# A change to a kernel

A Trainium2 kernel in Tile. Each change is traced through the code before it is run; then its result is given, and at the end why.

## The inputs

From the reference program:

~~~python
D_MODEL = 1024
BATCH = 1
SEQ = 256
DEPTH = 2
HEAD_DIM = 64
NSA_HEADS = 8
NSA_KV_GROUPS = 2
NSA_CMP_BLOCK = 32
NSA_CMP_STRIDE = 16
NSA_CMP_HIDDEN = 128
NSA_SEL_BLOCK = 64
NSA_TOP_N = 16
NSA_WINDOW = 512
MOBA_HEADS = 8
MOBA_BLOCK = 256
MOBA_TOP_K = 3
GLA_HEADS = 4
GLA_DK = D_MODEL // (2 * GLA_HEADS)
GLA_DV = D_MODEL // GLA_HEADS
GLA_GATE_RANK = 16
GLA_TAU = 16.0
GLA_CHUNK = 64
Q_BLOCK = 32
LN_EPS = 1e-5
DEEPNORM_ALPHA = (2.0 * DEPTH) ** 0.25
DEEPNORM_BETA = (8.0 * DEPTH) ** -0.25
NEG = -1e30
FORCE_BONUS = 1e4
NSA_W = NSA_HEADS * HEAD_DIM
NSA_KV_W = NSA_KV_GROUPS * HEAD_DIM
MOBA_W = MOBA_HEADS * HEAD_DIM
MIX_W = NSA_W + MOBA_W
EVEN_SPLITS = (NSA_W, 6 * NSA_KV_W, 3 * NSA_HEADS, NSA_W, MOBA_W, MOBA_W, MOBA_W, MOBA_W)
EVEN_IN = sum(EVEN_SPLITS)
ODD_SPLITS = (GLA_HEADS * GLA_DK, GLA_HEADS * GLA_DK, GLA_HEADS * GLA_DV, GLA_GATE_RANK, GLA_HEADS * GLA_DV)
ODD_IN = sum(ODD_SPLITS)
kernel_name = "nsa_moba_gla_deepnorm_hybrid"
def setup_inputs(seed: int = 0) -> dict:
    key = jax.random.key(seed)
    ks = jax.random.split(key, 16)
    NE = (DEPTH + 1) // 2
    NO = DEPTH // 2
    f32 = jnp.float32
    def nrm(k, shape, scale):
        return jax.random.normal(k, shape, f32) * scale
    L, hd, HID = NSA_CMP_BLOCK, HEAD_DIM, NSA_CMP_HIDDEN
    return {
        "x": jax.random.normal(ks[0], (BATCH, SEQ, D_MODEL), f32),
        "ev_w_in": nrm(ks[1], (NE, D_MODEL, EVEN_IN), D_MODEL ** -0.5),
        "ev_cmp_pos": nrm(ks[2], (NE, 2, L, hd), 0.02),
        "ev_cmp_w1": nrm(ks[3], (NE, 2, L * hd, HID), (L * hd) ** -0.5),
        "ev_cmp_b1": nrm(ks[4], (NE, 2, HID), 0.01),
        "ev_cmp_w2": nrm(ks[5], (NE, 2, HID, hd), HID ** -0.5),
        "ev_w_out": nrm(ks[6], (NE, MIX_W, D_MODEL), DEEPNORM_BETA * MIX_W ** -0.5),
        "ev_ln_g": 1.0 + nrm(ks[7], (NE, D_MODEL), 0.01),
        "ev_ln_b": nrm(ks[8], (NE, D_MODEL), 0.01),
        "od_w_in": nrm(ks[9], (NO, D_MODEL, ODD_IN), D_MODEL ** -0.5),
        "od_gate_w2": nrm(ks[10], (NO, GLA_GATE_RANK, GLA_HEADS * GLA_DK), GLA_GATE_RANK ** -0.5),
        "od_gate_b": nrm(ks[11], (NO, GLA_HEADS * GLA_DK), 0.1),
        "od_gn_g": 1.0 + nrm(ks[12], (NO, GLA_HEADS * GLA_DV), 0.01),
        "od_w_out": nrm(ks[13], (NO, GLA_HEADS * GLA_DV, D_MODEL), DEEPNORM_BETA * (GLA_HEADS * GLA_DV) ** -0.5),
        "od_ln_g": 1.0 + nrm(ks[14], (NO, D_MODEL), 0.01),
        "od_ln_b": nrm(ks[15], (NO, D_MODEL), 0.01),
    }
def setup_inputs(seed=0):
    import zlib
    import numpy as np
    out = dict(_drawn_inputs(seed))
    spreads = {}
    factors = {'ev_cmp_pos': 31.076,
     'ev_cmp_b1': 60.023,
     'ev_ln_g': 15.048,
     'ev_ln_b': 33.942,
     'od_gate_w2': 2.695,
     'od_gate_b': 6.244,
     'od_gn_g': 200.0,
     'od_ln_g': 189.898,
     'od_ln_b': 189.284}
    for name, (base, spread) in spreads.items():
        noise = np.random.default_rng([zlib.crc32(name.encode()), seed]).standard_normal(out[name].shape)
        drawn = base * np.exp(spread * noise) if base else spread * noise
        out[name] = __import__('jax').numpy.asarray(drawn.astype(out[name].dtype))
    for name, factor in factors.items():
        out[name] = (out[name] * factor).astype(out[name].dtype)
    return out
~~~

## The kernel

This version passes the check below. Parts that the changes do not touch are left out, as marked.

~~~python
from contextlib import ExitStack
import concourse.bass as bass
import concourse.tile as tile
from concourse import mybir
from concourse.masks import make_identity
F32 = mybir.dt.float32
F32R = mybir.dt.float32r
BF16 = mybir.dt.bfloat16
I8 = mybir.dt.int8
AF = mybir.ActivationFunctionType
ALU = mybir.AluOpType
AX = mybir.AxisListType
P = 128
D = 1024
S = 256
KC = D // P
NC = S // P
HD = 64
NH = 8
# ... lines 20 to 29 stand in the diff
BANKS = {'d': 3, 's': 2, 't': 2, 'o': 1}
ALPHA = 4.0 ** 0.25
EPS = 1e-5
TAU = 16.0
GH = 4
DV = 256
BIG = 1e30
def build(tc, I, out):
    nc = tc.nc
    V = nc.vector
    A = nc.scalar
    G = nc.gpsimd
    T = nc.tensor
    ENG = {"V": V, "G": G}
    uid = [0]
    def nm(s):
        uid[0] += 1
        return f"{s}_{uid[0]}"
    with ExitStack() as ctx:
        def pool(name, bufs=1, stack=ctx, **kw):
            return stack.enter_context(tc.tile_pool(name=name, bufs=bufs, **kw))
        cp = pool("cp")
# ... lines 52 to 55 left out
        def bank(tag):
            return ps.tile([P, 512], F32, tag=tag, bufs=BANKS[tag], name=nm(tag))
        def split_psum(hi, lo, src):
            A.copy(hi, src)
            V.tensor_sub(lo, src, hi.bitcast(F32))
        def cols(w, *parts):
            def pieces(half):
                out = []
                off = 0
                for c0, n in parts:
                    out.append((lambda r, o=off, n=n: r[:, :, o:o + n], w[:, 4 * half:4 * half + 4, c0:c0 + n]))
                    off += n
                return out
            return pieces
# ... lines 70 to 73 left out
        def add_w(pieces, n, paired=False, fine=False):
            plan.append((pieces, n, paired, fine))
            return len(plan) - 1
# ... lines 77 to 110 left out
        def weights(i, ahead=2):
            top = min(2 * len(plan), 2 * i + 2 + ahead)
            while len(loaded) < top:
                while len(raws) < min(2 * len(plan), len(loaded) + 5):
                    raws.append(load_w(*divmod(len(raws), 2)))
                loaded.append(split_w(*divmod(len(loaded), 2), raws[len(loaded)]))
            return loaded[2 * i:2 * i + 2]
# ... lines 118 to 120 left out
        def denseB(o, w, i, xt):
            xh, xl = xt
            s = slice(i * P, (i + 1) * P)
            terms = []
            for k in range(KC):
                wh, wl = (t[:, k % KH_, s] for t in w[k // KH_])
                terms += [(wh, xh[:, k]), (wh, xl[:, k]), (wl, xh[:, k])]
            products(o, terms)
        def denseA(o, w, c, xt):
            s = slice(c * P, (c + 1) * P)
            terms = []
            for k in range(KC):
                wh, wl = (t[:, k % KH_] for t in w[k // KH_])
                xh, xl = (t[:, k, s] for t in xt)
                terms += [(xh, wh), (xh, wl), (xl, wh)]
            products(o, terms)
# ... lines 137 to 139 left out
        def transpose_rows(src, c, xt, hs_=(0, 1), tag="t"):
            for h in hs_:
                pt = bank(tag)
# ... lines 143 to 149 left out
        def load_x(q, t, h, n):
            xd = I["x"][0].rearrange("(c p) d -> p c d", p=P)
            for c in range(NC):
                q.dma_start(t[c][:, h * n:(h + 1) * n], xd[:, c, h * n:(h + 1) * n])
        idle = cp.tile([P, 512], BF16, tag="lng", name="idle")
# ... lines 155 to 162 left out
        def new_x():
            return [cp.tile([P, D], F32, tag=f"x{c}", name=nm("x")) for c in range(NC)]
        x = new_x()
        load_x(nc.sync, x, 0, D // 2)
        ident = cp.tile([P, P], F32, name="ident")
# ... lines 168 to 171 left out
        lnb = {}
        def load_ln(which):
            for n in ("g", "b"):
                t = cp.tile([P, D], F32, tag="ln" + n, name=nm("ln" + n))
                nc.sync.dma_start(t, I[f"{which}_ln_{n}"].broadcast_to([P, D]))
                lnb[which, n] = t
        class LayerNorm:
            def __init__(self, xv, c, which):
                self.x, self.c, self.w = xv[c], c, which
                self.st = cp.tile([P, 4, 6], F32, tag="lnst", bufs=2, name=nm("lnst"))
# ... lines 182 to 186 left out
            def finish(self, dst):
# ... lines 188 to 193 left out
                if dst is None:
# ... lines 195 to 198 left out
                    G.tensor_tensor(x[:, sl], x[:, sl], b[:, sl], ALU.add)
                    for sl in qs[:3]:
                        V.scalar_tensor_tensor(x[:, sl], x[:, sl], mv[:, 0:1], g[:, sl], ALU.subtract, ALU.mult)
                        V.scalar_tensor_tensor(x[:, sl], x[:, sl], rs[:, 0:1], b[:, sl], ALU.mult, ALU.add)
                    return
                V.tensor_scalar(rs[:, 1:2], mv[:, 0:1], -1.0, None, ALU.mult)
                for sl in qs[:2]:
                    A.activation(x[:, sl], x[:, sl], AF.Identity, bias=rs[:, 1:2])
                    G.tensor_tensor(x[:, sl], x[:, sl], g[:, sl], ALU.mult)
                for sl in qs[2:]:
                    V.scalar_tensor_tensor(x[:, sl], x[:, sl], mv[:, 0:1], g[:, sl], ALU.subtract, ALU.mult)
                for sl in qs[2:] + qs[:2]:
                    V.scalar_tensor_tensor(x[:, sl], x[:, sl], rs[:, 0:1], b[:, sl], ALU.mult, ALU.add)
                    nc.sync.dma_start(dst[:, self.c, sl], x[:, sl])
        We = I["ev_w_in"][0].rearrange("(k p) n -> p k n", p=P)
        Wo = I["ev_w_out"][0]
        WoN = Wo[0:512].rearrange("(g t d) n -> g d t n", g=2, t=4)
        WoM = Wo[512:1024].rearrange("(k p) n -> p k n", p=P)
# ... lines 217 to 229 stand in the diff
            elif kind == "z":
                i_mix[step] = add_w(cols(We, (3352 + 256 * (j - 2), 256)), 256)
        i_eo = []
        for j in range(4):
            cs = slice(256 * j, 256 * j + 256)
            i_eo.append(add_w(lambda half, cs=cs: [(lambda r: r, WoM[:, :, cs])] if half else
                              [(lambda r, g=g: r[g * HD:(g + 1) * HD], WoN[g][:, :, cs]) for g in range(2)], 256))
        vt = lambda j: add_w(cols(Wd, (1024 + 260 * j, 260)), 260)
        i_gv = {j: vt(j) for j in (3, 0, 1)}
        i_gq, i_gk = [], []
        for j in range(2):
            i_gq.append(add_w(cols(Wd, (256 * j, 256)), 256))
            i_gk.append(add_w(cols(Wd, (512 + 256 * j, 256)), 256))
        i_gv[2] = vt(2)
        i_gz = [add_w(cols(Wd, (2064 + 256 * j, 256)), 256) for j in range(4)]
        i_oo = [add_w(cols(WoO, (256 * j, 256)), 256) for j in range(4)]
        raws.append(load_w(0, 0))
        load_x(nc.sync, x, 1, D // 2)
# ... lines 248 to 255 stand in the diff
        G.iota(distc, pattern=[[P, NC], [-16, 16]], base=-31, channel_multiplier=1,
               allow_small_or_imprecise_dtypes=True)
        ahead = cm.tile([P, S], F32, tag="kT2_1", name="ahead")
        b8 = ep.tile([P, NH, S], BF16, name="b8")
        V.tensor_scalar(ahead, dist, 0.0, 8.0 * BIG, ALU.min, ALU.mult)
        V.scalar_tensor_tensor(dist, dist, -4.0, ahead, ALU.mult, ALU.add)
        for h in range(NH):
            V.tensor_scalar(b8[:, h], dist, 2.0 ** -h, None, ALU.mult)
        aheadc = cm.tile([P, NC, 16], F32, name="aheadc")
        bc8 = ep.tile([P, NC, 4, 2, 16], F32, name="bc8")
        seen = ep.tile([P, NC], F32, name="seen")
        V.tensor_scalar(seen, distc[:, :, 0], 0.0, None, ALU.is_ge)
        V.tensor_scalar(aheadc, distc, 0.0, 8.0 * BIG, ALU.min, ALU.mult)
        V.scalar_tensor_tensor(distc, distc, -4.0, aheadc, ALU.mult, ALU.add)
        for t in range(4):
            for g in range(2):
                G.tensor_scalar(bc8[:, :, t, g, :], distc, 2.0 ** -(4 * g + t), None, ALU.mult)
        xt = new_xt()
        with tc.manual_schedule(engines={nc.tensor.engine, nc.scalar.engine, nc.vector.engine}):
# ... lines 275 to 285 left out
            loaded.append(split_w(0, 0, raws[0]))
            warm(1)
            for c in range(NC):
                if c == 1:
                    first((0, 1), False)
                transpose_rows(x[c], c, xt, (1,), "s")
            loaded.append(split_w(0, 1, raws[1]))
            first((0, 1), True)
            for k in range(2, KC, 2):
                first((k, k + 1), False)
                first((k, k + 1), True)
        halves = (slice(0, HD), slice(HD, P))
        def products2(outs, terms):
            for n, (a, b) in enumerate(terms):
                for g, o in enumerate(outs):
                    T.matmul(o, a[halves[g]], b[halves[g]], start=(n == 0), stop=(n == len(terms) - 1))
        KH = ep.tile([P, 2, S], F32R, name="KH")
        KL = ep.tile([P, 2, S], F32R, name="KL")
# ... lines 304 to 318 stand in the diff
        nc.sync.dma_start(rows[32:34, :], I["ev_cmp_b1"][0])
        nc.sync.dma_start(rows[34:42, :], I["od_gn_g"][0].rearrange("(a p) -> a p", p=P))
# ... lines 321 to 341 stand in the diff
                for r in range(2):
                    A.copy(kT2[r * HD:(r + 1) * HD, g, :], pv[g * HD:(g + 1) * HD, r, :])
            s = cm.tile([P, 16, 2, 16], F32, name=f"st{k}")
            G.memset(s[:, :, :, NCMP:], 0.0)
            pos = cst[:, 16 * k:16 * k + 16]
            for g in range(2):
                for u in range(2):
                    src = kT2[:, g, 8 * u:8 * u + 120].rearrange("p (n m) -> p m n", m=8)
# ... lines 350 to 470 stand in the diff
                    vs = slice(b * P + g * HD, b * P + (g + 1) * HD)
                    T.matmul(po[g * HD:(g + 1) * HD, P:S], Vn[:, 1, vs], pts[g][:, 2, b, :], start=False, stop=False,
                             tile_position=(0, g * HD), skip_group_check=True)
            for b in range(2):
                for g in range(2):
                    vs = slice(b * P + g * HD, b * P + (g + 1) * HD)
# ... lines 477 to 510 stand in the diff
        osb = {}
        def keep_o(k, po):
# ... lines 513 to 549 stand in the diff
        def level_mask(li):
            m = cp.tile([P, P], F32, tag="mask", name=nm("mask"))
            mc = cp.tile([P, 32], F32, tag="maskc", name=nm("maskc"))
            if li == 6:
                V.tensor_reduce(diag, ident.rearrange("p (a n) -> p n a", n=32), AX.X, ALU.add)
                return
            tc.keep_in_program_order(G.memset(m, 1.0))
            if li == 5:
                v = m.rearrange("p (n s) -> p n s", s=32)
                G.affine_select(v, v, [[-32, 4], [0, 32]], ALU.is_ge, 0.0, base=0, channel_multiplier=1)
                G.affine_select(m, m, [[1, P]], ALU.is_gt, 0.0, base=0, channel_multiplier=-1)
                G.affine_select(v, v, [[32, 4], [0, 32]], ALU.is_ge, 0.0, base=31, channel_multiplier=-1)
                V.tensor_reduce(mc, m.rearrange("p (a n) -> p n a", n=32), AX.X, ALU.add)
                V.tensor_copy(upper, mc)
                return
            s = 1 << li
            n = P // (2 * s)
            for q in range(2):
                v = m.rearrange("p (n two s) -> p n two s", two=2, s=s)[:, :, 1 - q, :]
                G.affine_select(v, v, [[-2 * s, n], [0, s]], ALU.is_ge, 0.0, base=-s * q, channel_multiplier=1)
# ... lines 570 to 591 stand in the diff
            pd = bank("d")
            denseA(pd[:, :256], w, c, mt)
            ln.piece(pd[:, :256], slice(256 * j, 256 * j + 256))
        def out_proj(i_w, mt, which, dst, after):
            lns = [LayerNorm(x, c, which) for c in range(NC)]
            ws = []
            for j in range(4):
                ws.append(weights(i_w[j], AHEAD_O[j]))
                out_piece(lns[0], ws[j], j, 0, mt)
                if j == 0:
                    out_piece(lns[1], ws[j], j, 1, mt)
            lns[0].finish(dst)
# ... lines 604 to 606 left out
            lns[1].finish(dst)
            after(1)
        out_proj(i_eo, mx, "ev", None, lambda c: transpose_rows(x[c], c, x1t))
        op = pool("op", reuse_waits="tile")
        ob = pool("ob", 2, reuse_waits="tile")
# ... lines 612 to 619 left out
        gwh = ob.tile([P, 512], F32R, tag="mb", name="gwh")
        gwl = ob.tile([P, 512], F32R, tag="mb", name="gwl")
# ... lines 622 to 626 left out
        def v_tile(j, c, ahead):
            pd = bank("d")
# ... lines 629 to 633 left out
        with tc.high_priority():
            pt = bank("t")
# ... lines 636 to 664 left out
                t = cp.tile([P, D], F32, tag="lng" if i == 1 else "lnb", name=nm("dd"))
# ... lines 666 to 694 left out
        def level(s, dd):
# ... lines 696 to 698 left out
            mb_ = ob.tile([P, GH, P], F32, tag="mb", name=nm("mb"))
# ... lines 700 to 714 left out
            if s <= 16:
                for h in range(GH):
                    for j in range(4):
                        js = slice(32 * j, 32 * j + 32)
                        T.matmul(pa[js, 32 * h:32 * h + 32], ma[:, h, js], mb_[:, h, js], start=True, stop=True,
                                 tile_position=(0, 32 * j))
                li = s.bit_length() - 1
# ... lines 722 to 725 left out
            for h in range(GH):
# ... lines 727 to 729 left out
                for a in (0, 64):
                    rows, other = slice(a, a + 64), (64 - a if s == 64 else a)
                    cols_ = slice(other, other + 64)
                    T.matmul(pv[rows, h, cols_], ma[:, h, rows], mb_[:, h, cols_], start=True, stop=True,
                             tile_position=(0, a))
# ... lines 735 to 745 left out
        for j in range(2):
            for i in range(2):
                pd = bank("d")
                denseB(pd[:, :S], weights(i_gq[j]), i, x1t)
                A.activation(gq[:, 2 * j + i], pd[:, :S], AF.Copy, scale=float(P) ** -0.5)
            for i in range(2):
                pd = bank("d")
# ... lines 753 to 755 left out
        for c in range(NC):
            for h in range(GH):
                for j in range(4):
                    js = slice(32 * j, 32 * j + 32)
                    cs = slice(c * P + 32 * j, c * P + 32 * j + 32)
                    o = (c * GH + h) * 32
                    T.matmul(pa[js, o:o + 32], gk[:, h, cs], gq[:, h, cs], start=True, stop=True,
                             tile_position=(0, 32 * j))
# ... lines 764 to 768 left out
        for i, s in enumerate(steps):
# ... lines 770 to 772 left out
            if s == 32:
                pt = bank("t")
# ... lines 775 to 791 left out
        for c in range(NC):
            po = [bank("o"), bank("s")] if c == 0 else [bank("s"), bank("o")]
            outs = [po[h // 2][:, (h % 2) * DV:(h % 2 + 1) * DV] for h in range(GH)]
            for h, o in enumerate(outs):
                vs = slice(h * DV, (h + 1) * DV)
# ... lines 797 to 808 left out
        for j in range(4):
            js = slice(256 * j, 256 * j + 256)
            for c in range(NC):
                pd = bank("d")
                denseA(pd[:, :256], weights(i_gz[j]), c, x1t)
                th = ob.tile([P, 256], F32, tag="tho", bufs=4, name=nm("tho"))
                A.activation(th, pd[:, :256], AF.Tanh, scale=0.5)
                V.scalar_tensor_tensor(th, th, 1.0, pd[:, :256], ALU.add, ALU.mult)
                V.tensor_tensor(gon[:, c, js], gon[:, c, js], th, ALU.mult)
                pt = bank("t")
                ts_ = slice(c * P, (c + 1) * P)
                ks = (2 * j, 2 * j + 1)
                for i, k in enumerate(ks):
                    T.transpose(pt[:, i * P:(i + 1) * P], gon[:, c, k * P:(k + 1) * P], ident)
                for i, k in enumerate(ks):
                    A.activation(m2t[0][:, k, ts_], pt[:, i * P:(i + 1) * P], AF.Copy, scale=gnh[:, k:k + 1])
                for i, k in enumerate(ks):
                    V.scalar_tensor_tensor(m2t[1][:, k, ts_], pt[:, i * P:(i + 1) * P], gnh[:, k:k + 1],
                                           m2t[0][:, k, ts_].bitcast(F32), ALU.mult, ALU.subtract)
        load_ln("od")
        outd = out[0].rearrange("(c p) d -> p c d", p=P)
        out_proj(i_oo, m2t, "od", outd, lambda c: None)
_INS = ["x", "ev_w_in", "ev_cmp_pos", "ev_cmp_w1", "ev_cmp_b1", "ev_cmp_w2", "ev_w_out", "ev_ln_g", "ev_ln_b",
        "od_w_in", "od_gate_w2", "od_gate_b", "od_gn_g", "od_w_out", "od_ln_g", "od_ln_b"]
def kernel(**inputs):
# ... lines 834 to 840 stand in the diff
        arrays[name] = a
        I[name] = nc.dram_tensor(name, a.shape, mybir.dt.from_np(a.dtype), kind="ExternalInput").ap()
    out = nc.dram_tensor("out", (1, S, D), F32, kind="ExternalOutput").ap()
    with tile.TileContext(nc, schedule_with_timeline_sim=True) as tc:
        build(tc, I, out)
    r = run_bass_kernel_spmd(nc, [arrays], core_ids=[0])
    return r.results[0]["out"]
~~~

## The check

Each version is built for the chip and then run in the instruction-level simulator with its race detector on. The run must end, and the outputs must be finite and agree with the reference within bounds. A version can fail by a data race, a semaphore race, a deadlock, NaN or inf, wrong values, a read of memory that it has not written, or a refusal by the build. The simulator fills memory that was never written with NaN and refuses most reads of bytes that still belong to an earlier tile. Tile gives a tile its slot at its first write; tiles of one tag take their slots in the order in which the code first writes them, while other ready work may be reordered; a deadlock over slots is found when the kernel is built.

## Change 1, to the kernel above

~~~diff
--- before.py
+++ after.py
@@ -20,10 +20,13 @@
 NCMP = 15
 WMAX = 280
 AHEAD_O = (2, 2, 1, 5)
-SEQ = 'n0 v0 k0 n1 q0 v1 p1 p0 n2 k1 q1 z0 n3 p2 p3 z1 z2 z3'
-X_AT = 16
+SEQ = """Q0.0 Q0.1 C0.0 N0a C0.1 N0b V0.0 w V0.1 h N0c Q1.0 N0d g Q1.1 N1a v0.0 s N1b v0.1 t k0.0 N1c k0.1 N1d u N2a
+q0.0 N0e N2b q0.1 N1e M0a v1.0 N2c M1a v1.1 N2d k1.0 M0c N3a k1.1 M1c N2e N3b q1.0 M0e q1.1 M1e M2a z0.0 N3c M3a
+z0.1 N3d z1.0 M2c N3e z1.1 M3c z2.0 M2e z2.1 M3e z3.0 z3.1"""
+W1_AT = "Q0.0"
+LN_AT = "v0.0"
+X_AT = "z3.1"
 MK_BUFS = 2
-TH_OWN = 1
 LO_ON = ("VVVV VVVG VVVG VGGG VGGG VGVV VVVG VVVG VVGG VVVV VVVG VGVG VVVG VVGG VVGG VVVV VVVG VVVG "
          "VGVG VGGG VVVG VVVG VGGG VVGG VGGG VGVV VGVG VVVV VVVG VVVG VVVV VVVG VVVV VVVG VGGG").split()
 LEVEL_ON = "G--G VVVG GVVV GVVG GVGG VVVG GVGG VVVV".split()
@@ -217,13 +220,18 @@
         Wd = I["od_w_in"][0].rearrange("(k p) n -> p k n", p=P)
         WoO = I["od_w_out"][0].rearrange("(k p) n -> p k n", p=P)
         i_k = add_w(cols(We, (768, 128), (1024, 128)), 256, fine=True)
-        i_q = [add_w(cols(We, (128 * j, 128), (256 + 128 * j, 128)), 256, True) for j in range(2)]
-        i_cmp = add_w(cols(We, (512, 256)), 256)
-        i_v = add_w(cols(We, (896, 128), (1152, 152)), 280)
         i_mix = {}
         for step in SEQ.split():
-            kind, j = step[0], int(step[1])
-            if kind in "qkv":
+            if step[-2:] != ".0":
+                continue
+            kind, j, step = step[0], int(step[1]), step[:2]
+            if kind == "Q":
+                i_mix[step] = add_w(cols(We, (128 * j, 128), (256 + 128 * j, 128)), 256, True)
+            elif kind == "C":
+                i_mix[step] = add_w(cols(We, (512, 256)), 256)
+            elif kind == "V":
+                i_mix[step] = add_w(cols(We, (896, 128), (1152, 152)), 280)
+            elif kind in "qkv":
                 i_mix[step] = add_w(cols(We, ({"q": 1816, "k": 2328, "v": 2840}[kind] + 256 * j, 256)), 256)
             elif kind == "z" and j < 2:
                 i_mix[step] = add_w(cols(We, (1304 + 128 * j, 128), (1560 + 128 * j, 128)), 256, True)
@@ -248,8 +256,8 @@
         raws.append(load_w(0, 1))
         ev = ExitStack()
         ep = pool("ep", stack=ev, reuse_waits="tile")
-        cm_stack = ExitStack()
-        cm = pool("cm", stack=cm_stack)
+        cm = pool("cm", stack=ev)
+        eb = pool("eb", 2, stack=ev, reuse_waits="tile")
         dist = cm.tile([P, S], F32, tag="kT2_0", name="dist")
         G.iota(dist, pattern=[[-1, S]], base=P, channel_multiplier=1, allow_small_or_imprecise_dtypes=True)
         distc = cm.tile([P, NC, 16], F32, name="distc")
@@ -304,15 +312,6 @@
         weights(i_k)
         for i, pd in enumerate(pks):
             split_psum(KH[:, i], KL[:, i], pd[:, :S])
-        Q = []
-        for j in range(2):
-            for i in range(2):
-                pd = bank("d")
-                denseB(pd[:, :S], weights(i_q[j]), i, xt)
-                q = [ep.tile([P, S], F32R, name=f"Q{n}{2 * j + i}") for n in "hl"]
-                split_psum(*q, pd[:, :S])
-                Q.append(q)
-        weights(i_cmp)
         rows = cp.tile([42, P], F32, name="rows")
         for k in range(2):
             nc.sync.dma_start(rows[16 * k:16 * k + 16, :], I["ev_cmp_pos"][0, k].rearrange("(m r) d -> m (r d)", r=2))
@@ -321,21 +320,32 @@
         w2 = cm.tile([P, 2, 2, HD], F32, name="w2")
         for k in range(2):
             nc.sync.dma_start(w2[:, :, k, :], I["ev_cmp_w2"][0].rearrange("k h d -> h k d"))
-        w1 = []
+        w1 = {}
         for k in range(2):
-            t = cm.tile([P, 16, P], F32, name=f"w1_{k}")
-            nc.sync.dma_start(t, I["ev_cmp_w1"][0, k].rearrange("(m p) h -> p m h", p=P))
-            w1.append(t)
+            for u in range(2):
+                t = cp.tile([P, 8, P], F32, tag=("x0", "x1", "lng", "lnb")[2 * k + u], name=f"w1_{k}{u}")
+                w1[k, u] = t
+        def load_w1():
+            for (k, u), t in w1.items():
+                nc.sync.dma_start(t, I["ev_cmp_w1"][0, k].rearrange("(m p) h -> p m h", p=P)[:, 8 * u:8 * u + 8])
         cst = cp.tile([P, 42], F32, name="cst")
-        pt = bank("t")
-        T.transpose(pt[:, :42], rows, ident[:42, :42])
-        V.tensor_copy(cst, pt[:, :42])
         b1h = cm.tile([P, 2], F32, name="b1h")
-        V.tensor_scalar(b1h, cst[:, 32:34], 0.5, None, ALU.mult)
+        Q = []
+        def queries(j, i):
+            pd = bank("d")
+            denseB(pd[:, :S], weights(i_mix[f"Q{j}"]), i, xt)
+            q = [ep.tile([P, S], F32R, name=f"Q{n}{2 * j + i}") for n in "hl"]
+            split_psum(*q, pd[:, :S])
+            Q.append(q)
         st = []
-        for k in range(2):
+        def cmp_rows(j, k):
             pd = bank("d")
-            denseB(pd[:, :S], weights(i_cmp), k, xt)
+            denseB(pd[:, :S], weights(i_mix["C0"]), k, xt)
+            if k == 0:
+                pt = bank("t")
+                T.transpose(pt[:, :42], rows, ident[:42, :42])
+                V.tensor_copy(cst, pt[:, :42])
+                V.tensor_scalar(b1h, cst[:, 32:34], 0.5, None, ALU.mult)
             kT2 = cm.tile([P, 2, P], F32, tag=f"kT2_{k}", name=f"kT2_{k}")
             pv = pd[:, :S].rearrange("p (u r) -> p r u", r=2)
             for g in range(2):
@@ -350,121 +360,145 @@
                     V.tensor_tensor(s[:, 8 * u:8 * u + 8, g, :NCMP], src,
                                     pos[:, 8 * u:8 * u + 8, None].to_broadcast([P, 8, NCMP]), ALU.add)
             st.append(s)
-        pc = bank("t")
-        for m in range(16):
+        cmp, pairs = {}, {}
+        def cmp_w():
+            pc = bank("t")
+            for m in range(16):
+                for k in range(2):
+                    j = 2 * k + m % 2
+                    T.matmul(pc[32 * j:32 * j + 32, :P], st[k][:, m].rearrange("p g n -> p (g n)"),
+                             w1[k, m // 8][:, m % 8], start=(m < 2), stop=(m >= 14), tile_position=(0, 32 * j))
+            cmp["part"] = part = cm.tile([P, P], F32, name="part")
+            V.tensor_copy(part, pc[:, :P])
+            cmp["fold"] = fold = cm.tile([P, 2, 32], F32, name="fold")
+            iv = ident.rearrange("p (k r n) -> p k r n", k=2, r=2)
+            G.tensor_tensor(fold, iv[:, :, 0, :], iv[:, :, 1, :], ALU.add)
+        def cmp_h():
+            ph = bank("t")
+            T.matmul(ph[:, :64], cmp["part"], cmp["fold"].rearrange("p k n -> p (k n)"), start=True, stop=True)
+            cmp["hid"] = hid = cm.tile([P, 2, 32], F32, name="hid")
+            hth = cm.tile([P, 2, 32], F32, tag="kT2_0", name="hth")
+            hu = cm.tile([P, 2, 32], F32, name="hu")
             for k in range(2):
-                j = 2 * k + m % 2
-                T.matmul(pc[32 * j:32 * j + 32, :P], st[k][:, m].rearrange("p g n -> p (g n)"), w1[k][:, m],
-                         start=(m < 2), stop=(m >= 14), tile_position=(0, 32 * j))
-        part = cm.tile([P, P], F32, name="part")
-        V.tensor_copy(part, pc[:, :P])
-        fold = cm.tile([P, 2, 32], F32, name="fold")
-        iv = ident.rearrange("p (k r n) -> p k r n", k=2, r=2)
-        G.tensor_tensor(fold, iv[:, :, 0, :], iv[:, :, 1, :], ALU.add)
-        ph = bank("t")
-        T.matmul(ph[:, :64], part, fold.rearrange("p k n -> p (k n)"), start=True, stop=True)
-        hid = cm.tile([P, 2, 32], F32, name="hid")
-        hth = cm.tile([P, 2, 32], F32, tag="kT2_0", name="hth")
-        hu = cm.tile([P, 2, 32], F32, name="hu")
-        for k in range(2):
-            A.activation(hth[:, k], ph[:, 32 * k:32 * k + 32], AF.Tanh, bias=b1h[:, k:k + 1], scale=0.5)
-            V.tensor_scalar(hu[:, k], ph[:, 32 * k:32 * k + 32], cst[:, 32 + k:33 + k], None, ALU.add)
-        V.scalar_tensor_tensor(hid, hth, 1.0, hu, ALU.add, ALU.mult)
-        pk = bank("t")
-        T.matmul(pk[:, :32], w2[:, 0].rearrange("p a d -> p (a d)"), hid[:, 0], start=True, stop=True)
-        kcf = ep.tile([P, 2, 16], F32, name="kcf")
-        G.memset(kcf, 0.0)
-        for g in range(2):
-            V.tensor_scalar(kcf[halves[g], g], pk[halves[g], 16 * g:16 * g + 16], 0.5, None, ALU.mult)
-        mb = cm.tile([P, NH], F32, name="mb")
-        V.tensor_reduce(mb, ident.rearrange("p (a n) -> p a n", n=16), AX.X, ALU.add)
-        V.tensor_scalar(mb, mb, 0.5, None, ALU.mult)
-        hrep = cm.tile([P, 4, 32], F32, name="hrep")
-        V.tensor_copy(hrep, hid[:, 1:2, :].to_broadcast([P, 4, 32]))
-        pvv = bank("t")
-        T.matmul(pvv[:, :HD], hrep.rearrange("p a n -> p (a n)"), w2[:, 1, 0], start=True, stop=True)
-        vblk = ep.tile([P, NH, HD], F32, name="vblk")
-        V.tensor_tensor(vblk, pvv[:, None, :HD].to_broadcast([P, NH, HD]), mb[:, :, None].to_broadcast([P, NH, HD]),
-                        ALU.mult)
-        cm_stack.close()
-        eb = pool("eb", 2, stack=ev, reuse_waits="tile")
+                A.activation(hth[:, k], ph[:, 32 * k:32 * k + 32], AF.Tanh, bias=b1h[:, k:k + 1], scale=0.5)
+                V.tensor_scalar(hu[:, k], ph[:, 32 * k:32 * k + 32], cst[:, 32 + k:33 + k], None, ALU.add)
+            V.scalar_tensor_tensor(hid, hth, 1.0, hu, ALU.add, ALU.mult)
+            cmp["hrep"] = hrep = cm.tile([P, 4, 32], F32, name="hrep")
+            V.tensor_copy(hrep, hid[:, 1:2, :].to_broadcast([P, 4, 32]))
+        def cmp_g():
+            pk = bank("t")
+            T.matmul(pk[:, :32], w2[:, 0].rearrange("p a d -> p (a d)"), cmp["hid"][:, 0], start=True, stop=True)
+            kcf = cmp["kcf"] = ep.tile([P, 2, 16], F32, name="kcf")
+            G.memset(kcf, 0.0)
+            for g in range(2):
+                V.tensor_scalar(kcf[halves[g], g], pk[halves[g], 16 * g:16 * g + 16], 0.5, None, ALU.mult)
+            mb = cm.tile([P, NH], F32, name="mb")
+            V.tensor_reduce(mb, ident.rearrange("p (a n) -> p a n", n=16), AX.X, ALU.add)
+            V.tensor_scalar(mb, mb, 0.5, None, ALU.mult)
+            pvv = bank("t")
+            T.matmul(pvv[:, :HD], cmp["hrep"].rearrange("p a n -> p (a n)"), w2[:, 1, 0], start=True, stop=True)
+            vblk = cmp["vblk"] = ep.tile([P, NH, HD], F32, name="vblk")
+            V.tensor_tensor(vblk, pvv[:, None, :HD].to_broadcast([P, NH, HD]),
+                            mb[:, :, None].to_broadcast([P, NH, HD]), ALU.mult)
         Vn = ep.tile([P, NC, 256], F32, name="Vn")
         sig = ep.tile([P, NC, NH, 3], F32, name="sig")
-        for c in range(NC):
+        def values(j, c):
             pd = bank("d")
-            denseA(pd[:, :280], weights(i_v), c, xt)
+            denseA(pd[:, :280], weights(i_mix["V0"]), c, xt)
             V.tensor_copy(Vn[:, c], pd[:, :256])
             A.activation(sig[:, c], pd[:, 256:280].rearrange("p (h b) -> p h b", b=3), AF.Exp, scale=-1.0)
-        V.tensor_scalar(sig, sig, 1.0, None, ALU.add)
-        V.reciprocal(sig, sig)
-        psT = bank("t")
-        for n in range(2):
-            for t in range(4):
-                T.matmul(psT[32 * t:32 * t + 32, :S], kcf.rearrange("p g n -> p (g n)"),
-                         Q[t][n].bitcast(F32), start=(n == 0), stop=(n == 1), tile_position=(0, 32 * t))
-        scT = eb.tile([P, S], F32, tag="ng", name="scT")
-        A.copy(scT, psT[:, :S])
-        pss = bank("s")
-        for c in range(NC):
-            T.transpose(pss[:, c * P:(c + 1) * P], scT[:, c * P:(c + 1) * P], ident)
-        pcT = ep.tile([P, NC, P], F32, name="pcT")
-        sc = ep.tile([P, 16, 16], F32, name="sc")
-        V.tensor_tensor(sc, pss[:, :256].rearrange("p (a n) -> p a n", n=16),
-                        bc8.rearrange("p c t g n -> p (c t g) n"), ALU.add)
-        scm = ep.tile([P, 16], F32, name="scm")
-        V.tensor_reduce(scm, sc, AX.X, ALU.max)
-        V.tensor_tensor(sc, sc, scm[:, :, None].to_broadcast([P, 16, 16]), ALU.subtract)
-        A.activation(sc, sc, AF.Exp, scale=0.125)
-        scl = ep.tile([P, 16], F32, name="scl")
-        V.tensor_reduce(scl, sc, AX.X, ALU.add)
-        V.reciprocal(scl, scl)
-        for c in range(NC):
-            V.scalar_tensor_tensor(scl[:, 8 * c:8 * c + 8].rearrange("p (t g) -> p t g", g=2),
-                                   scl[:, 8 * c:8 * c + 8].rearrange("p (t g) -> p t g", g=2), seen[:, c:c + 1],
-                                   sig[:, c].rearrange("p (g t) b -> p t g b", g=2)[:, :, :, 0], ALU.mult, ALU.mult)
-        V.tensor_tensor(sc, sc, scl[:, :, None].to_broadcast([P, 16, 16]), ALU.mult)
-        pt = bank("t")
-        for c in range(NC):
-            T.transpose(pt[:, c * P:(c + 1) * P], sc[:, 8 * c:8 * c + 8, :].rearrange("p a n -> p (a n)"), ident)
-        V.tensor_copy(pcT, pt[:, :256].rearrange("p (c q) -> p c q", c=2))
-        def exps(pS, c, h, sm):
-            nb, w = pS.shape[1], P * (c + 1)
-            ng = eb.tile([P, 2, S], F32, tag="ng", name=nm("ng"))
-            pr = eb.tile([P, 2, S], F32, tag="pr", bufs=3, name=nm("pr"))
-            for b in range(nb):
-                V.tensor_tensor_reduce(ng[:, b, :w], pS[:, b], b8[:, h, S - w:], -0.125, 3e38, ALU.add, ALU.min,
-                                       sm[:, 0, b:b + 1])
-                A.activation(pr[:, b, :w], ng[:, b, :w], AF.Exp, bias=sm[:, 0, b:b + 1], scale=-1.0,
-                             accum_out=sm[:, 1, b:b + 1])
-            return pr
-        def sums():
-            return eb.tile([P, 2, 3, 2], F32, tag="sm", bufs=4, name=nm("sm"))
-        def nsa_pair(t):
-            pts = [eb.tile([P, 3, 2, P], F32, tag="PT", bufs=3, name=nm("PT")) for g in range(2)]
+            if c == 1:
+                V.tensor_scalar(sig, sig, 1.0, None, ALU.add)
+                V.reciprocal(sig, sig)
+                cmp["sig"] = sig
+                for key in [k for k in pairs if k[0] == "n"]:
+                    nsa_scale(*key[1:])
+        def cmp_s():
+            psT = bank("t")
+            for n in range(2):
+                for t in range(4):
+                    T.matmul(psT[32 * t:32 * t + 32, :S], cmp["kcf"].rearrange("p g n -> p (g n)"),
+                             Q[t][n].bitcast(F32), start=(n == 0), stop=(n == 1), tile_position=(0, 32 * t))
+            cmp["scT"] = scT = eb.tile([P, S], F32, tag="ng", bufs=4, name="scT")
+            A.copy(scT, psT[:, :S])
+        def cmp_t():
+            pss = bank("t")
             for c in range(NC):
-                w = P * (c + 1)
-                pS = [bank("s")[:, :2 * w].rearrange("p (b k) -> p b k", b=2) for g in range(2)]
-                qh, ql = (q[:, c * P:(c + 1) * P] for q in Q[t])
-                kh, kl = (k[:, :, :w] for k in (KH, KL))
-                products2(pS, [(qh, kh), (ql, kh), (qh, kl)])
-                sm = sums()
-                prs = [exps(pS[g], c, 4 * g + t, sm[:, g]) for g in range(2)]
-                V.reciprocal(sm[:, :, 2], sm[:, :, 1])
-                V.tensor_tensor(sm[:, :, 2], sm[:, :, 2], sig[:, c].rearrange("p (g t) b -> p t g b", g=2)[:, t, :, 1:3],
-                                ALU.mult)
-                for g, pr in enumerate(prs):
+                T.transpose(pss[:, c * P:(c + 1) * P], cmp["scT"][:, c * P:(c + 1) * P], ident)
+            sc = cmp["sc"] = ep.tile([P, 16, 16], F32, name="sc")
+            V.tensor_tensor(sc, pss[:, :256].rearrange("p (a n) -> p a n", n=16),
+                            bc8.rearrange("p c t g n -> p (c t g) n"), ALU.add)
+            scm = ep.tile([P, 16], F32, name="scm")
+            V.tensor_reduce(scm, sc, AX.X, ALU.max)
+            V.tensor_tensor(sc, sc, scm[:, :, None].to_broadcast([P, 16, 16]), ALU.subtract)
+            A.activation(sc, sc, AF.Exp, scale=0.125)
+            scl = ep.tile([P, 16], F32, name="scl")
+            V.tensor_reduce(scl, sc, AX.X, ALU.add)
+            V.reciprocal(scl, scl)
+            for c in range(NC):
+                cs = scl[:, 8 * c:8 * c + 8].rearrange("p (t g) -> p t g", g=2)
+                V.scalar_tensor_tensor(cs, cs, seen[:, c:c + 1],
+                                       sig[:, c].rearrange("p (g t) b -> p t g b", g=2)[:, :, :, 0], ALU.mult, ALU.mult)
+            V.tensor_tensor(sc, sc, scl[:, :, None].to_broadcast([P, 16, 16]), ALU.mult)
+        def cmp_u():
+            pt = bank("t")
+            for c in range(NC):
+                T.transpose(pt[:, c * P:(c + 1) * P], cmp["sc"][:, 8 * c:8 * c + 8, :].rearrange("p a n -> p (a n)"),
+                            ident)
+            pcT = cmp["pcT"] = ep.tile([P, NC, P], F32, name="pcT")
+            V.tensor_copy(pcT, pt[:, :256].rearrange("p (c q) -> p c q", c=2))
+        def exps(pS, pr, h, sm):
+            w = pS.shape[1]
+            ng = eb.tile([P, S], F32, tag="ng", bufs=4, name=nm("ng"))
+            V.tensor_tensor_reduce(ng[:, :w], pS, b8[:, h, S - w:], -0.125, 3e38, ALU.add, ALU.min, sm[:, 0:1])
+            A.activation(pr, ng[:, :w], AF.Exp, bias=sm[:, 0:1], scale=-1.0, accum_out=sm[:, 1:2])
+        def new_pr():
+            return eb.tile([P, 2, S], F32, tag="pr", bufs=6, name=nm("pr"))
+        def new_sm():
+            return eb.tile([P, 2, 2, 3], F32, tag="sm", bufs=8, name=nm("sm"))
+        def nsa_scores(t, c):
+            w = P * (c + 1)
+            pS = [bank("s")[:, :2 * w].rearrange("p (b k) -> p b k", b=2) for g in range(2)]
+            qh, ql = (q[:, c * P:(c + 1) * P] for q in Q[t])
+            kh, kl = (k[:, :, :w] for k in (KH, KL))
+            products2(pS, [(qh, kh), (ql, kh), (qh, kl)])
+            sm = new_sm()
+            prs = [new_pr() for g in range(2)]
+            for g in range(2):
+                for b in range(2):
+                    exps(pS[g][:, b], prs[g][:, b, :w], 4 * g + t, sm[:, g, b])
+            pairs["n", t, c] = prs, sm
+            if "sig" in cmp:
+                nsa_scale(t, c)
+        def nsa_scale(t, c):
+            w = P * (c + 1)
+            prs, sm = pairs["n", t, c]
+            V.reciprocal(sm[:, :, :, 2], sm[:, :, :, 1])
+            V.tensor_tensor(sm[:, :, :, 2], sm[:, :, :, 2],
+                            sig[:, c].rearrange("p (g t) b -> p t g b", g=2)[:, t, :, 1:3], ALU.mult)
+            for g in range(2):
+                for b in range(2):
+                    V.tensor_scalar(prs[g][:, b, :w], prs[g][:, b, :w], sm[:, g, b, 2:3], None, ALU.mult)
+        def new_pt():
+            return [eb.tile([P, 3, 2, P], F32, tag="PT", bufs=4, name=nm("PT")) for g in range(2)]
+        def nsa_transposes(t, c):
+            if ("N", t) not in pairs:
+                pairs["N", t] = new_pt()
+            for g, pr in enumerate(pairs["n", t, c][0]):
+                pt = bank("t")
+                for kc in range(c + 1):
                     for b in range(2):
-                        V.tensor_scalar(pr[:, b, :w], pr[:, b, :w], sm[:, g, 2, b:b + 1], None, ALU.mult)
-                    pt = bank("t")
-                    for kc in range(c + 1):
-                        for b in range(2):
-                            o = (2 * kc + b) * P
-                            T.transpose(pt[:, o:o + P], pr[:, b, kc * P:(kc + 1) * P], ident)
-                    dst = pts[g][:, 0] if c == 0 else pts[g][:, 1:3].rearrange("p a b q -> p (a b) q")
-                    A.copy(dst, pt[:, :2 * w].rearrange("p (a q) -> p a q", q=P))
+                        o = (2 * kc + b) * P
+                        T.transpose(pt[:, o:o + P], pr[:, b, kc * P:(kc + 1) * P], ident)
+                PT = pairs["N", t][g]
+                dst = PT[:, 0] if c == 0 else PT[:, 1:3].rearrange("p a b q -> p (a b) q")
+                A.copy(dst, pt[:, :2 * P * (c + 1)].rearrange("p (a q) -> p a q", q=P))
+        def nsa_outputs(t):
+            pts = pairs["N", t]
             po = bank("o")
             for g in range(2):
-                T.matmul(po[g * HD:(g + 1) * HD, :S], vblk[:, 2 * t + g, :], pcT.rearrange("p c q -> p (c q)"),
+                T.matmul(po[g * HD:(g + 1) * HD, :S], cmp["vblk"][:, 2 * t + g, :],
+                         cmp["pcT"].rearrange("p c q -> p (c q)"),
                          start=True, stop=False, tile_position=(0, g * HD), skip_group_check=True)
             for b in range(2):
                 for g in range(2):
@@ -477,34 +511,42 @@
                     T.matmul(po[g * HD:(g + 1) * HD, :S], Vn[:, 0, vs], pts[g][:, 0:2, b, :], start=False,
                              stop=(b == 1), tile_position=(0, g * HD), skip_group_check=True)
             keep_o(t, po)
-        def moba_pair(t):
-            pts = []
+        def moba_scores(t):
             pS = [bank("s") for g in range(2)]
-            for c in range(NC):
+            for c in reversed(range(NC)):
                 o, w = P * c, P * (c + 1)
                 qh, ql = (q[:, c * P:(c + 1) * P] for q in mQ[t])
                 kh, kl = (k[:, :w] for k in mK[t])
                 products2([p[:, o:o + w] for p in pS], [(qh, kh), (ql, kh), (qh, kl)])
-            sm = [sums() for c in range(NC)]
+            sm = new_sm()
+            prs = [new_pr() for g in range(2)]
             for g in range(2):
-                PT = eb.tile([P, 3, 2, P], F32, tag="PT", bufs=3, name=nm("PTm"))[:, :, 0, :]
+                for c in range(NC):
+                    o, w = P * c, P * (c + 1)
+                    exps(pS[g][:, o:o + w], prs[g][:, c, :w], 2 * t + g, sm[:, g, c])
+            V.reciprocal(sm[:, :, :, 2], sm[:, :, :, 1])
+            for g in range(2):
+                for c in range(NC):
+                    w = P * (c + 1)
+                    V.tensor_scalar(prs[g][:, c, :w], prs[g][:, c, :w], sm[:, g, c, 2:3], None, ALU.mult)
+            pairs["m", t] = prs
+        def moba_transposes(t):
+            pairs["M", t] = new_pt()
+            for g, pr in enumerate(pairs["m", t]):
                 pt = bank("t")
                 for c in range(NC):
-                    w = P * (c + 1)
-                    pr = exps(pS[g][:, P * c:P * c + w].rearrange("p (b k) -> p b k", b=1), c, 2 * t + g, sm[c][:, g])
-                    V.reciprocal(sm[c][:, g, 2, :1], sm[c][:, g, 1, :1])
-                    V.tensor_scalar(pr[:, 0, :w], pr[:, 0, :w], sm[c][:, g, 2, :1], None, ALU.mult)
                     for kc in range(c + 1):
                         o = (c + kc) * P
-                        T.transpose(pt[:, o:o + P], pr[:, 0, kc * P:(kc + 1) * P], ident)
-                A.copy(PT, pt[:, :3 * P].rearrange("p (a q) -> p a q", q=P))
-                pts.append(PT)
+                        T.transpose(pt[:, o:o + P], pr[:, c, kc * P:(kc + 1) * P], ident)
+                A.copy(pairs["M", t][g][:, :, 0, :], pt[:, :3 * P].rearrange("p (a q) -> p a q", q=P))
+        def moba_outputs(t):
             po = bank("o")
             for c in range(NC):
                 for kc in range(c + 1):
                     for g in range(2):
                         vs = slice((2 * t + g) * HD, (2 * t + g + 1) * HD)
-                        T.matmul(po[g * HD:(g + 1) * HD, c * P:(c + 1) * P], Vm[:, kc, vs], pts[g][:, c + kc, :],
+                        T.matmul(po[g * HD:(g + 1) * HD, c * P:(c + 1) * P], Vm[0][:, kc, vs],
+                                 pairs["M", t][g][:, c + kc, 0, :],
                                  start=(kc == 0), stop=(kc == c), tile_position=(0, g * HD), skip_group_check=True)
             keep_o(4 + t, po)
         mx = new_xt()
@@ -513,37 +555,38 @@
             t = ep.tile([P, S], F32, tag="osb", bufs=8, name=nm("osb"))
             A.activation(t, po[:, :S], AF.Copy, scale=0.5)
             osb[k] = t
-        def gate(k, w, i):
+        def gate(j, i):
+            k = 2 * j + i
             pd = bank("d")
-            denseB(pd[:, :S], w, i, xt)
+            denseB(pd[:, :S], weights(i_mix[f"z{j}"]), i, xt)
             pz = pd[:, :S]
-            th = eb.tile([P, S], F32, tag="th" if TH_OWN else "mk0", bufs=TH_OWN or MK_BUFS, name=nm("th"))
-            g2 = eb.tile([P, S], F32, tag="g2" if TH_OWN else "mk1", bufs=TH_OWN or MK_BUFS, name=nm("g2"))
+            th = eb.tile([P, S], F32, tag="th", bufs=1, name=nm("th"))
+            g2 = eb.tile([P, S], F32, tag="g2", bufs=1, name=nm("g2"))
             A.activation(th, pz, AF.Tanh, scale=0.5)
             V.scalar_tensor_tensor(g2, th, 1.0, pz, ALU.add, ALU.mult)
             V.tensor_tensor(g2, g2, osb[k], ALU.mult)
             A.copy(mx[0][:, k, :], g2)
             V.tensor_sub(mx[1][:, k, :], g2, mx[0][:, k, :].bitcast(F32))
-        Vm = cp.tile([P, NC, D // 2], F32, tag="x0", name="Vm")
         mQ, mK = {}, {}
-        def moba_q(j):
-            q = cp.tile([P, 2, 2, S], F32R, tag="x1", name=nm("mq"))
-            for i in range(2):
-                pd = bank("d")
-                denseB(pd[:, :S], weights(i_mix[f"q{j}"]), i, xt)
-                mQ[2 * j + i] = [q[:, i, n] for n in range(2)]
-                split_psum(*mQ[2 * j + i], pd[:, :S])
-        def moba_k(j):
-            for i in range(2):
-                pd = bank("d")
-                denseB(pd[:, :S], weights(i_mix[f"k{j}"]), i, xt)
-                mK[2 * j + i] = [eb.tile([P, S], F32R, tag=f"mk{n}", bufs=MK_BUFS, name=nm("mk")) for n in range(2)]
-                split_psum(*mK[2 * j + i], pd[:, :S])
-        def moba_v(j):
-            for c in range(NC):
-                pd = bank("d")
-                denseA(pd[:, :256], weights(i_mix[f"v{j}"]), c, xt)
-                V.tensor_copy(Vm[:, c, 256 * j:256 * j + 256], pd[:, :256])
+        def moba_q(j, i):
+            if i == 0:
+                mQ["tile"] = cp.tile([P, 2, 2, S], F32R, tag="x1", name=nm("mq"))
+            pd = bank("d")
+            denseB(pd[:, :S], weights(i_mix[f"q{j}"]), i, xt)
+            mQ[2 * j + i] = [mQ["tile"][:, i, n] for n in range(2)]
+            split_psum(*mQ[2 * j + i], pd[:, :S])
+        def moba_k(j, i):
+            pd = bank("d")
+            denseB(pd[:, :S], weights(i_mix[f"k{j}"]), i, xt)
+            mK[2 * j + i] = [eb.tile([P, S], F32R, tag=f"mk{n}", bufs=MK_BUFS, name=nm("mk")) for n in range(2)]
+            split_psum(*mK[2 * j + i], pd[:, :S])
+        Vm = []
+        def moba_v(j, c):
+            if not Vm:
+                Vm.append(cp.tile([P, NC, D // 2], F32, tag="x0", name="Vm"))
+            pd = bank("d")
+            denseA(pd[:, :256], weights(i_mix[f"v{j}"]), c, xt)
+            V.tensor_copy(Vm[0][:, c, 256 * j:256 * j + 256], pd[:, :256])
         lvm = cp.tile([P, 5, 32], I8, name="lvm")
         upper = cp.tile([P, 32], I8, name="upper")
         diag = cp.tile([P, 32], F32, name="diag")
@@ -570,22 +613,31 @@
                 G.affine_select(v, v, [[2 * s, n], [0, s]], ALU.is_ge, 0.0, base=s - 1 + s * q, channel_multiplier=-1)
             V.tensor_reduce(mc, m.rearrange("p (a n) -> p n a", n=32), AX.X, ALU.add)
             V.tensor_copy(lvm[:, li], mc)
-        def gates(j):
-            for i in range(2):
-                gate(2 * j + i, weights(i_mix[f"z{j}"]), i)
-        does = {"n": nsa_pair, "p": moba_pair, "q": moba_q, "k": moba_k, "v": moba_v, "z": gates}
+        dense = {"Q": queries, "C": cmp_rows, "V": values, "q": moba_q, "k": moba_k, "v": moba_v, "z": gate}
+        stages = {"Na": lambda t: nsa_scores(t, 1), "Nb": lambda t: nsa_scores(t, 0),
+                  "Nc": lambda t: nsa_transposes(t, 1), "Nd": lambda t: nsa_transposes(t, 0), "Ne": nsa_outputs,
+                  "Ma": moba_scores, "Mc": moba_transposes, "Me": moba_outputs}
+        alone = {"w": cmp_w, "h": cmp_h, "g": cmp_g, "s": cmp_s, "t": cmp_t, "u": cmp_u}
         masks = iter(range(7))
-        for n, step in enumerate(SEQ.split()):
-            does[step[0]](int(step[1]))
-            if step[0] in "qkvz":
-                for li in masks:
-                    level_mask(li)
-                    break
-            if n == 1:
-                load_ln("ev")
-            if n == X_AT:
-                x = new_x()
-                load_x(A, x, 0, D)
+        with tc.manual_schedule(engines={nc.tensor.engine}):
+            for step in SEQ.split():
+                if "." in step:
+                    dense[step[0]](int(step[1]), int(step[3]))
+                    if step[0] in "qkz" and step[3] == "1":
+                        for li in masks:
+                            level_mask(li)
+                            break
+                elif len(step) == 3:
+                    stages[step[0] + step[2]](int(step[1]))
+                else:
+                    alone[step]()
+                if step == W1_AT:
+                    load_w1()
+                if step == LN_AT:
+                    load_ln("ev")
+                if step == X_AT:
+                    x = new_x()
+                    load_x(A, x, 0, D)
         ev.close()
         x1t = new_xt()
         def out_piece(ln, w, j, c, mt):
@@ -834,7 +886,7 @@
     import numpy as np
     import concourse.bacc as bacc
     from concourse.bass_utils import run_bass_kernel_spmd
-    nc = bacc.Bacc("TRN2", target_bir_lowering=False, num_devices=1)
+    nc = bacc.Bacc("TRN2", target_bir_lowering=False, num_devices=1, dynamic_dma_scratch_size=1024)
     arrays, I = {}, {}
     for name in _INS:
         a = np.ascontiguousarray(inputs[name])
~~~

### Trace

1. Hunks in order.
 - Constants: `SEQ` becomes fine-grained steps, `TH_OWN` goes, and three `_AT` markers hold step names.
 - Plan: `i_q`, `i_cmp`, `i_v` move into `i_mix` under Q, C, V.
 - Pools: `cm` joins stack `ev`, and `eb` opens beside it.
 - Queries and compression become functions. `w1` becomes four [128,8,128] tiles on cp tags x0, x1, lng, lnb.
 - Attention splits into scores, transposes and outputs. Bufs become pr 6, ng 4, sm 8, PT 4. `pss` moves from bank s to t.
 - MoBA projections and gates work per half. The loop sits in `manual_schedule` for the tensor engine only.
 - `Bacc` gets `dynamic_dma_scratch_size=1024`.

2. Does the weight plan still match its use? The ".0" steps add, in order, Q0 C0 V0 Q1 v0 k0 q0 v1 k1 q1 z0 z1 z2 z3. `step[:2]` gives keys such as "Q0" and "z2", which the unchanged z branch also uses. The uses run in that order, each pair's second half before the next pair's first. `weights` therefore consumes monotonically with the same two halves ahead. The plan has 1+4+10=15 entries before `i_eo`; the old one had 1+2+1+1+10=15. Later indices are unmoved.

3. w1 on borrowed tags. Bytes: 8·128·4 = 4096, equal to x's D·4 and to the layer-norm rows. On x0 the writes run x[0], w1_00, Vm, new x; on x1 x[1], w1_01, mq twice, new x; on lng idle, w1_10, ln g. `load_w1()` follows "Q0.0", after the transposes that read x. `w` (cmp_w) precedes v0.0, which writes Vm, and q0.0, which writes mq. `load_ln` runs after v0.0. So every successor waits on readers already earlier on PE. m=0 reads `w1[k,0][:,0]`, m=7 reads `[k,0][:,7]`, m=15 reads `[k,1][:,7]`; the DMA slice `8*u:8*u+8` supplies each of them.

4. Producers before readers in the compression chain. C0.0 writes `cst` and `b1h`; C0.0 and C0.1 fill `st`; w makes `part` and `fold`; h makes `hid` and `hrep`; g makes `kcf` and `vblk`; s needs Q[0..3], and Q1.1 precedes it; t needs `scT` and `sig`, set in V0.1; u makes `pcT`. N0e comes after u. `hth` takes tag kT2_0 after `kT2` is consumed into `st`. No name is read before its writer.

5. Late sig. N0a and N0b run before V0.1, so "sig" is absent and scaling is deferred. `values` at c==1 calls `nsa_scale` for both keys, and N0c follows. Later scores scale at once. `sm[:, :, :, 2]` is [P,2,2] over (g,b), matching `[:, t, :, 1:3]`. The exp column is `sm[:,1:2]` and the bias `sm[:,0:1]`, both filled by `exps`. Each pair is scaled once.

6. Could pr's six slots block PE? Two per score step. Live counts: N0a 2, N0b 4; N0c, N0d to 0; N1a 2, N1b 4; N1c, N1d to 0; N2a 2, N2b 4, M0a 6; N2c 4, M1a 6; N2d 4; M0c 2, N3a 4; M1c 2, N3b 4; M2a 6; N3c 4, M3a 6. The peak is six, and each release precedes the next request on PE. sm stays under 8. For ng, `scT` holds one of 4 from s to t while N1b passes through the other three.

7. PT is tighter: 4 slots, two per pair, in order N0 N1 N2 M0 M1 N3 M2 M3. N2c comes after N0e, M0c after N1e. M1c, however, comes before N2e, with N2 and M0 holding all four. Is that a cycle? M1c's PE work only transposes into two t banks, freed by M0c's copies. The blocked instructions are the `A.copy` into PT. PE goes on to N2e, which needs bank o (freed by `keep_o` of N1), N2's PT, `vblk` and `pcT`, and no t bank. N2e then frees two slots and the copies run. Only PE is held in program order, so ACT can place N2's `keep_o` and other work as readiness allows. The next t request is N3c, after N2e. N3 follows M0e, M2c follows M1e, M3c follows N3e. This place closes.

8. Other rings. mk has two bufs: k1.0 writes after M0a, k1.1 after M1a. mq's second tile at q1.0 follows M1a. Bank o has one buffer and in these steps is drained by `keep_o` each time. Gates read osb[0..7]: z1.1 needs osb[3], and N3e is just before; z2.0 needs M0e; z3.1 needs M3e, listed earlier. All eight osb slots exist. The x reload after z3.1 waits for M3e and M3a, already issued.

9. PSUM flags. MoBA now does c=1 (columns 128:384) then c=0 (0:128) in one bank. Each `products2` call finishes its group before the next start. By the Trainium skill's PSUM page, a first matmul clears written-bits over the bank, not data, so the finished c=1 values stay readable. g=0 and g=1, different row tiles, use different banks. That page warns of different row tiles sharing one bank; in the score steps s is always taken in pairs with readers in between, and `pss` no longer shifts that pairing.

10. MoBA layout. Scores put c in pr's second axis; transposes read kc ≤ c, so c=0 touches only its first 128 written columns. PT index c+kc covers 0,1,2. `Vm[0]` halves v0 and v1 precede M0e. NSA: N*a writes PT via c=1 `[1:3]`, N*d writes `[0]`; outputs come later, so all three are written.

11. Masks: k0.1, q0.1, k1.1, q1.1, z0.1, z1.1, z2.1 call all seven levels; z3.1 finds none left. `tensor_tensor_reduce` and the activation take one PSUM tensor input at most, and no GPSIMD operand is in PSUM.

12. Space. cm leaves 16 KiB of w1 and keeps about 9 KiB, now beside eb. eb grows by 6 KiB in pr and 3 KiB in PT; ng is unchanged at 4 KiB. Against the old overlap of cm and eb that is roughly 18 KiB more, partly met by the smaller scratch; the Trainium skill gives 16 KiB per partition as the usual carveout, used for the software-generated descriptors. The printed DMAs go on sync and scalar queues; `load_w` is left out. The total cannot be formed, so no refusal is established.

13. Weighing. No printed line gives a fault. The riskiest access is M1c's PT write before N2e, closed by PE holding only transposes there and by the two t banks. Residual risk is space or the small scratch. The forecast is a pass.

Verdict before the run: it passes the check (chance of passing: 77 in 100).

### Result

The version passed the check. It also gave the right result on a Trainium2 chip.

## Why change 1 passed

A near version read memory that it had not written, or went out of bounds:

~~~text
RuntimeError: Attempt to read data for sbuf tensor sig_287 (id: 47) accessed memory that's uninitialized
~~~

From that version to this one:

~~~diff
--- before.py
+++ after.py
@@ -361,5 +361,5 @@
                                     pos[:, 8 * u:8 * u + 8, None].to_broadcast([P, 8, NCMP]), ALU.add)
             st.append(s)
-        cmp = {}
+        cmp, pairs = {}, {}
         def cmp_w():
             pc = bank("t")
@@ -411,4 +411,7 @@
                 V.tensor_scalar(sig, sig, 1.0, None, ALU.add)
                 V.reciprocal(sig, sig)
+                cmp["sig"] = sig
+                for key in [k for k in pairs if k[0] == "n"]:
+                    nsa_scale(*key[1:])
         def cmp_s():
             psT = bank("t")
@@ -454,5 +457,4 @@
         def new_sm():
             return eb.tile([P, 2, 2, 3], F32, tag="sm", bufs=8, name=nm("sm"))
-        pairs = {}
         def nsa_scores(t, c):
             w = P * (c + 1)
@@ -466,4 +468,10 @@
                 for b in range(2):
                     exps(pS[g][:, b], prs[g][:, b, :w], 4 * g + t, sm[:, g, b])
+            pairs["n", t, c] = prs, sm
+            if "sig" in cmp:
+                nsa_scale(t, c)
+        def nsa_scale(t, c):
+            w = P * (c + 1)
+            prs, sm = pairs["n", t, c]
             V.reciprocal(sm[:, :, :, 2], sm[:, :, :, 1])
             V.tensor_tensor(sm[:, :, :, 2], sm[:, :, :, 2],
@@ -472,5 +480,4 @@
                 for b in range(2):
                     V.tensor_scalar(prs[g][:, b, :w], prs[g][:, b, :w], sm[:, g, b, 2:3], None, ALU.mult)
-            pairs["n", t, c] = prs
         def new_pt():
             return [eb.tile([P, 3, 2, P], F32, tag="PT", bufs=4, name=nm("PT")) for g in range(2)]
@@ -478,5 +485,5 @@
             if ("N", t) not in pairs:
                 pairs["N", t] = new_pt()
-            for g, pr in enumerate(pairs["n", t, c]):
+            for g, pr in enumerate(pairs["n", t, c][0]):
                 pt = bank("t")
                 for kc in range(c + 1):
~~~

The easiest place to break is the new order of steps. `SEQ` runs `N0a` and `N0b` before `V0.1`, yet `sig` is complete only after `values` has run for c = 0 and c = 1, followed by `V.tensor_scalar(sig, sig, 1.0, ...)` and `V.reciprocal(sig, sig)`.

Two lines hold it. `if "sig" in cmp:` keeps `nsa_scores` from reading `sig` early. At c == 1, `cmp["sig"] = sig` is set after the reciprocal, and the loop over `pairs` then calls `nsa_scale` for ("n", 0, 1) and ("n", 0, 0). `N0c` and `N0d` transpose `prs` only later, so each NSA pair is scaled once and before use.

In the near version the reciprocal and the multiplication by `sig` stood directly in `nsa_scores`. The hunks leave `SEQ` alone, so `N0a` read `sig` before any write in code order, and a read issued ahead of its writer has no earlier write to wait for. The message names `sig_287` as uninitialized, which fits that `V.tensor_tensor`; it does not print the instruction, but in the printed code the only reads of `sig` ahead of its first write are those in `N0a` and `N0b`. The deciding rule, that a tile must be written before it is read, comes from the message, and the order comes from the code.

The trace in hindsight. The forecast was right. Step 5 decided it: it found `N0a` and `N0b` ahead of `V0.1` and closed the read of `sig` with the deferred `nsa_scale`.

Step 10 is false in "N*a writes PT via c=1 `[1:3]`": `Na` is `nsa_scores(t, 1)` and writes `pr`. `Nc`, that is `nsa_transposes(t, 1)`, writes `[:, 1:3]`; `Nd` writes `[:, 0]`. The conclusion that all three parts are written before `Ne` stands.

Recounted and right: 15 plan entries, six `pr` slots at peak, four PT slots with `M1c` before `N2e`, seven masks, `cm` 9 KiB, `eb` up by 9 KiB.

Step 12 rested on left-out allocations and on `load_w`. The result settles its doubts over space and the smaller scratch, and bears out step 7's conclusion on slots.

To carry over. When steps of an unrolled Tile kernel are reordered, check for every tile shared between steps that each read still comes after the writes it needs in the new order. Where a read is deferred by a flag, check that the flag is set after the write and that the deferred work runs once, before its consumer.
